# A change to a kernel

A Trainium2 kernel in raw Bass. Each change is traced through the code before it is run; then its result is given, and at the end why.

## The inputs

From the reference program:

~~~python
D_MODEL = 2048
BATCH = 1
SEQ = 256
DEPTH = 1
HEAD_DIM = 128
NSA_HEADS = 8
NSA_KV_HEADS = 2
NSA_GROUP = NSA_HEADS // NSA_KV_HEADS
CMP_BLOCK = 32
CMP_STRIDE = 16
SEL_BLOCK = 64
N_SEL = 16
WINDOW = 512
SEL_QUERY_BLOCK = 64
FORCE_BONUS = 1e4
DSA_HEADS = 8
KV_LATENT = 256
IDX_HEADS = 4
IDX_DIM = 64
DSA_TOPK_MAX = 256
QUERY_BLOCK = 128
GMLP_GROUPS = 8
GMLP_GROUP_DIM = 128
GMLP_WIDTH = GMLP_GROUPS * GMLP_GROUP_DIM
GMLP_CHUNK = 128
N_BRANCHES = 3
BRANCH_WIDTH = D_MODEL // 2
KV_COLS = NSA_KV_HEADS * HEAD_DIM
IN_SPLITS = (NSA_HEADS * HEAD_DIM,
             KV_COLS, KV_COLS,
             KV_COLS, KV_COLS,
             KV_COLS, KV_COLS,
             NSA_HEADS * 3,
             DSA_HEADS * HEAD_DIM,
             KV_LATENT,
             IDX_HEADS * IDX_DIM,
             IDX_DIM,
             IDX_HEADS,
             2 * GMLP_WIDTH,
             N_BRANCHES * D_MODEL)
IN_COLS = sum(IN_SPLITS)
N_GROUPS = 4
EXPERTS_PER_GROUP = 4
~~~

The reference program's inputs, by name, type and shape:

~~~text
x: float32 [1, 256, 2048]
w_in: float32 [1, 2048, 12380]
cmp_w1: float32 [1, 2, 4096, 128]
cmp_w2: float32 [1, 2, 128, 128]
cmp_pe: float32 [1, 2, 32, 128]
w_uk: float32 [1, 8, 256, 128]
w_uv: float32 [1, 8, 256, 128]
kv_norm_g: float32 [1, 256]
gmlp_ln_g: float32 [1, 1024]
gmlp_ln_b: float32 [1, 1024]
gmlp_w_s: float32 [1, 8, 128, 128]
gmlp_b_s: float32 [1, 8, 128]
w_branch: float32 [1, 3, 1024, 2048]
w_out: float32 [1, 2048, 2048]
ln1_g: float32 [1, 2048]
ln1_b: float32 [1, 2048]
router_group_w: float32 [1, 2048, 4]
router_group_b: float32 [1, 4]
router_expert_w: float32 [1, 2048, 16]
router_expert_b: float32 [1, 16]
expert_w_gate: float32 [1, 16, 2048, 512]
expert_w_up: float32 [1, 16, 2048, 512]
expert_w_down: float32 [1, 16, 512, 2048]
ln2_g: float32 [1, 2048]
ln2_b: float32 [1, 2048]
~~~

## The kernel

This version passes the check below. Parts that the changes do not touch are left out, as marked.

~~~python
from contextlib import ExitStack, contextmanager
import numpy as np
import concourse.bass as bass
from concourse import mybir
F32, F32R, I32 = mybir.dt.float32, mybir.dt.float32r, mybir.dt.int32
ALU, ACT, AX = mybir.AluOpType, mybir.ActivationFunctionType, mybir.AxisListType
P = 128
D = 2048
S = 256
T = S // P
KT = D // P
HEADS, KV, HD = 8, 2, 128
# ... lines 13 to 16 left out
IH, ID = 4, 64
TOPK = min(256, S // 4)
GG = 8
W = 1024
NB = 3
NG, EG = 4, 4
NE = NG * EG
DE = 512
SLOTS = 64
# ... lines 26 to 36 stand in the diff
TAKEN = -3e38
C_QA, C_KC, C_KS, C_KW, C_GN = 0, 1024, 1536, 2048, 2560
C_QB, C_CKV, C_QI, C_KI, C_UV, C_GM = 2584, 3608, 3864, 4120, 4188, 6236
CW, CG = 16, 32
CT = 32
NKI = ID + IH
NGN = HEADS * 3
# ... lines 44 to 46 left out
QUADS = KT // 4
# ... lines 48 to 63 left out
def build(nc, A, out):
    offset = [1152]
    made = {}
    def at(name, off, shape, dt=F32):
        return nc.alloc_sbuf_tensor_at(name, shape, dt, offset=off)
# ... lines 69 to 73 left out
        made[name] = off
        return at(name, off, shape, dt)
    with ExitStack() as ctx:
        def sem(name):
            return ctx.enter_context(nc.semaphore(name))
# ... lines 79 to 105 left out
        UB = QUADS + 2
        BR = [2, 0, 1]
        U1 = U0 + NB * 4 * UB
# ... lines 109 to 116 left out
        xlo = sb("xlo", [P, KT, S], F32R)
# ... lines 118 to 120 left out
        qall = sb("qaT", [P, 2 * HEADS, S])
        made["qbT"] = made["qaT"] + HEADS * S * 4
        qaT, qbT = qall[:, 0:HEADS, :], qall[:, HEADS:, :]
        ksT, kwx = sb("ksT", [P, KV, S]), sb("kwx", [P, KV, CW + S])
        vs, vw = sb("vs", [P, T, KV * HD]), sb("vw", [P, T, KV * HD])
        ident = sb("ident", [P, P])
# ... lines 127 to 148 left out
        R, O1, O2 = made["acc"], made["o1"], made["o2"]
# ... lines 150 to 173 left out
        rel = at("rel", made["pT"] + 4096, [P, 2, 3 * P])
        top8 = at("top8", made["qst"], [P, T, 8])
        sgn = at("sgn", made["qst"] + 64, [P, T, NGN])
        mhi, mlo = at("mhi", O2, [P, KT, S], F32R), at("mlo", made["qaT"], [P, KT, S], F32R)
        xr = at("xr", made["xlo"], [P, T, D])
        xres3 = at("xres3", made["kwx"], [P, T, 512])
        out_acc = at("out_acc", O2, [P, T, D])
# ... lines 181 to 193 stand in the diff
        places.append(made["sig"])
        NP = len(places)
        places += [made["khT"], made["qst"]]
# ... lines 197 to 211 stand in the diff
        def carve(which, name, shape, dt=F32):
            off = small[which]
            small[which] += -(-int(np.prod(shape[1:])) * 4 // 32) * 32
# ... lines 215 to 223 stand in the diff
        wr, br = carve(1, "wr", [P, KT, RC]), carve(1, "br", [P, NG + NE])
        lg, ein = carve(1, "lg", [P, T, NG + NE]), carve(1, "ein", [P, T, NG + NE])
        oh1, oh2 = carve(1, "oh1", [P, T, NG + NE]), carve(1, "oh2", [P, T, NG + NE])
        top1, top2 = (carve(1, n, [P, T, 1 + NG]) for n in ("top1", "top2"))
        ahead, rank = carve(1, "ahead", [P, T * (1 + NG), 4, 7]), carve(1, "rank", [P, T, NG + NE])
        eg, ed4 = carve(1, "eg", [P, T, NG]), carve(1, "ed4", [P, T, NG])
        ed, gp, wt1, wt2 = (carve(1, n, [P, T]) for n in ("ed", "gp", "wt1", "wt2"))
        sel, comb, pos = (carve(1, n, [P, T, NE]) for n in ("sel", "comb", "pos"))
        cnt, runs = carve(1, "cnt", [P, PASSES]), carve(1, "runs", [P, 4], I32)
        warm, tot = carve(1, "warm", [P, 4]), carve(1, "tot", [P, T, NE])
        fold = carve(1, "fold", [P, NG + NE])
        sums, gbr = carve(1, "sums", [P, 2, NG + NE]), carve(1, "gbr", [P, 2, NG + NE])
        gb, gbT = at("gb", made["cT"], [2 * QUADS, 512]), carve(1, "gbT", [P, 2 * KT])
# ... lines 237 to 240 left out
        main = [ctx.enter_context(nc.psum_tensor(f"main{j}", [P, 2, 512], F32)) for j in range(2)]
        att = ctx.enter_context(nc.psum_tensor("att", [P, 4, 512], F32))
        def sems(names):
            return (sem(n) for n in names.split())
        landed = [sem(f"landed{j}") for j in range(RAW)]
        hi_done, lo_done, unit_used = sems("hi_done lo_done unit_used")
# ... lines 247 to 249 left out
        x_in = [sem(f"x_in{q}") for q in range(QUADS)]
        x_ps, x_hi, x_lo, consts, part_hi, part_lo = sems("x_ps x_hi x_lo consts part_hi part_lo")
# ... lines 252 to 271 left out
        mlanded = [sem(f"mlanded{j}") if shared[j] is None else landed[shared[j]] for j in range(len(places))]
        mbase = [0 if i is None else 16 * sum(1 for u in range(1, U1 + 4 * QUADS) if u % RAW == i) for i in shared]
        m_used, hot_ok, cmb_ok, xg_ps, xg_out, ws_t, wsl_out = sems("m_used hot_ok cmb_ok xg_ps xg_out ws_t wsl_out")
        silu_ok, h_ok, ht_ps, ht_out, y_ps, y_out, sc_ps, sc_free, y_hi, y_lo = sems("silu_ok h_ok ht_ps ht_out y_ps y_out sc_ps sc_free y_hi y_lo")
# ... lines 276 to 279 left out
        def expert_unit(r, pair, quarters=False):
            e = pair * 2 + r % 2
            if r < 4 * QUADS:
                q, name = r // 4, ("expert_w_gate", "expert_w_up")[r % 4 // 2]
                rows = A[name][0, bass.ds(e, 1), q * 512:(q + 1) * 512, :]
                return rows.rearrange("a (p k) f -> p a (k f)", p=P)
            if quarters:
                c = (r - 4 * QUADS) // 2
                return A["expert_w_down"][0, bass.ds(e, 1), :, c * 512:(c + 1) * 512].rearrange("a (f p) n -> p (a f) n", p=P)
            kf = (r - 4 * QUADS) // 2
            return A["expert_w_down"][0, bass.ds(e, 1), kf * P:(kf + 1) * P, :].rearrange("a p d -> p a d")
# ... lines 291 to 297 stand in the diff
                g = m * MU + r
                j = place(g)
                return j, mbase[j] + 16 * sum(loads_of(e) for e in range(g + 1) if place(e) == j)
            base = LOOP0 if turns[0] == "loop" else LAST0
            j = ring[(base + r) % MRAW]
            static = sum(loads_of(e) for e in range(FIRST * MU) if place(e) == j)
            turn = sum(1 for e in range(MU) if ring[(LOOP0 + e) % MRAW] == j)
            here = sum(1 for e in range(r + 1) if ring[(base + e) % MRAW] == j)
            return j, mbase[j] + 16 * (static + here) + turns[1] * (16 * turn)
        def load_unit(sp, r, pair, j, quarters=False):
# ... lines 308 to 310 left out
            sp.dma_start(dst, expert_unit(r, pair, quarters)).then_inc(mlanded[j], 16)
        def load_half(sp, g, i):
            j, cols = place(g), slice(i * UNIT // 2, (i + 1) * UNIT // 2)
            sp.dma_start(mraw[j][:, cols].unsqueeze(1), expert_unit(g % MU, g // MU)[:, :, cols]).then_inc(mlanded[j], 16)
        def load_last(sp, r, i, signal):
            cols = slice(i * 256, (i + 1) * 256)
            dst = mraw[ring[(LAST0 + r) % MRAW]][:].rearrange("p (f n) -> p f n", n=512)
            sp.dma_start(dst[:, :, cols], expert_unit(r, PAIRS - 1, True)[:, :, cols]).then_inc(signal, 16)
        def first_units(sp, some):
            for r in some:
                if r < 4:
                    sp.wait_ge(unit_used, U1)
                elif r < 6:
                    sp.wait_ge(m_ps, 8)
                elif r < 6 + RAW:
# ... lines 326 to 336 stand in the diff
                    load_half(sp, g, 0)
                for g in (NP + 2 * w, NP + 2 * w + 1):
                    sp.wait_ge(m_used, user_before(g) + 1)
                    load_half(sp, g, 1)
            for g in range(NP + 4, FIRST * MU):
                if user_before(g) is None:
# ... lines 343 to 348 left out
            with sp.Fori(0, turns) as m:
                sp.wait_ge(pair_done, m + 1)
                for r in range(MU):
                    sp.wait_ge(m_used, m * MU + FIRST * MU + r - MRAW + 1)
                    load_unit(sp, r, (m + FIRST) % PAIRS, ring[(LOOP0 + r) % MRAW])
            for r in range(MU):
                sp.wait_ge(m_used, turns * MU + FIRST * MU + r - MRAW + 1)
# ... lines 356 to 361 left out
            sp.wait_ge(m_used, turns * MU + FIRST * MU + L2R + 2)
            for dst, name in ((l2g, "ln2_g"), (l2b, "ln2_b")):
                sp.dma_start(dst[:], A[name].to_broadcast([P, D])).then_inc(l2_in, 16)
# ... lines 365 to 373 left out
        def moe_pe(pe, residual_T, route):
# ... lines 375 to 378 left out
            for t in range(T):
                pe.matmul(lt[:, t, :], lgT[:, t * P:(t + 1) * P], fold[:], start=(t == 0), stop=False,
                          skip_group_check=True)
# ... lines 382 to 398 left out
            pe.wait_ge(moe_const, 2)
            r_ = main[1][:, 0, :]
            flat = sel[:].rearrange("p t e -> p (t e)")
            pe.matmul(r_[:, 0:T * NE], before[:], flat, start=True, stop=False, skip_group_check=True)
            pe.matmul(r_[:, NE:T * NE], ones[:], sel[:, 0, :], start=False, stop=True,
                      skip_group_check=True).then_inc(pos_ps, 1)
# ... lines 405 to 416 stand in the diff
                    n = 2 * c + t
                    if n >= 2:
                        pe.wait_ge(sc_free, before * 8 + n)
                    rows, o = wsl[:, t * P:(t + 1) * P], scattered(n)
                    pe.matmul(o, rows, yhi[:, c % 2, :], start=True, stop=False)
                    pe.matmul(o, rows, ylo[:, c % 2, :], start=False, stop=True).then_inc(sc_ps, 1)
            def last_scatter(d, m):
                if pieces[d][2] == 512:
                    return scatter(d, m)
                c, c0, w = pieces[d]
                pe.wait_ge(y_out, d - 2)
                for t in range(T):
                    n = 2 * d + t
                    pe.wait_ge(sc_free, m * 8 + n)
                    pe.matmul(main[1][:, n % 2, 0:w], wsl[:, t * P:(t + 1) * P].bitcast(F32), ysb[:, c0:c0 + w],
# ... lines 432 to 442 stand in the diff
                            pe.wait_ge(landed_, value)
                        for kk in range(4):
                            k = 4 * q + kk
                            for a in range(2):
                                src = unit(4 * q + 2 * w + a)[0]
                                half = slice(a * SLOTS, (a + 1) * SLOTS)
                                ins = pe.matmul(main[0][half, w, :], xg[:, k, half], src[:, kk * DE:(kk + 1) * DE],
                                                start=(k == 0), stop=(k == KT - 1))
                                if kk == 3:
                                    ins.then_inc(m_used, 1)
                                elif kk == 1 and fixed == 0 and q == 0:
                                    ins.then_inc(lt_out, 1)
                def put(c):
# ... lines 456 to 476 stand in the diff
                ins.then_inc(ws_t, 1)
                gate_up(2)
                gate_up(3)
                put(3)
                for j in range(2):
                    pe.wait_ge(h_ok, 1 + j + m * 2)
                    for f in range(2):
                        ins = pe.transpose(main[1 - j][:, 0, f * P:(f + 1) * P], hh[:, (2 * j + f) * P:(2 * j + f + 1) * P],
                                           ident[:])
                    ins.then_inc(ht_ps, 1)
                if turns is not None and turns[0] == "last":
                    pe.wait_ge(l1_in, 80)
                    def bias(z):
# ... lines 490 to 515 left out
                    for z in range(Z):
                        t, cols = blocks[z]
                        pe.wait_ge(centred, centre_order.index(z) + 1)
                        pe.matmul(norm_bank(z), dg[:, t, :], out_acc[:, t, cols], start=False, stop=True,
                                  skip_group_check=True).then_inc(o_ps, 1)
# ... lines 521 to 546 left out
        def act_tail(act, copy_T):
            copy_T(2)
            act.wait_ge(lt_ps, 1)
            act.activation(lgT[:], att[:, 3, 0:S], ACT.Copy).then_inc(lt_out, 1)
            act.activation(warm[:, 0:1], rowok[:], ACT.Sqrt)
            for t in range(T):
                act.wait_ge(t_ps, 4 + t)
                act.activation(xT[:, :, t * P:(t + 1) * P], att[:, t, :].rearrange("p (k s) -> p k s", s=P),
                               ACT.Copy).then_inc(t_out, 1)
            act.wait_ge(l1_var, 1)
            act.activation(rstd[:], bag[:, :, 1], ACT.Sqrt).then_inc(l1_std, 1)
            act.wait_ge(l1_mul, 1)
            for t in range(T):
                act.activation(xr[:, t, :], xr[:, t, :], ACT.Identity, bias=nmr[:, t:t + 1],
                               scale=rstd[:, t:t + 1]).then_inc(z_ok, 1)
            act.activation(warm[:, 1:2], rowok[:], ACT.Exp)
            act.wait_ge(eg_in, 1)
# ... lines 564 to 578 stand in the diff
                for j in range(2):
                    cols = slice(j * 256, (j + 1) * 256)
                    act.activation(hh[:, cols], main[0][:, 0, cols], ACT.Silu).then_inc(silu_ok, 1)
                if not first:
                    act.wait_ge(sc_ps, m * 8)
                act.activation(wsl[:], main[1][:, 1, 0:S], ACT.Copy)
                for j in range(2):
                    act.wait_ge(ht_ps, 1 + j + m * 2)
                    act.activation(hT[:, 2 * j:2 * j + 2, :].rearrange("p f s -> p (f s)"), main[1 - j][:, 0, 0:256],
                                   ACT.Copy).then_inc(ht_out, 1)
                for c in range(3 if final else 4):
                    if c < 3:
                        act.wait_ge(y_ps, 1 + c + m * 3)
                    else:
                        act.wait_ge(m_used, MU + m * MU)
                    if c >= 2:
                        act.wait_ge(sc_ps, 2 * (c - 1) + m * 8)
                    act.activation(yhi[:, c % 2, :], att[:, c, :], ACT.Copy).then_inc(y_hi, 1)
                if final:
                    for d in (3, 4):
                        c, c0, w = pieces[d]
                        act.wait_ge(y_ps, 1 + d + m * 3)
                        act.activation(ysb[:, c0:c0 + w], y_of(d), ACT.Copy).then_inc(y_out, 1)
# ... lines 602 to 608 stand in the diff
            turns = act.value_load(runs[0:1, 0:1], min_val=1, max_val=1 + PAIRS * (PASSES - 1))
            with act.Fori(0, turns) as m:
                pair_step(m + FIRST, False)
                signal_pair()
            pair_step(turns + FIRST, True)
            act.activation(warm[:, 3:4], rowok[:], ACT.Sqrt)
            act.wait_ge(l2_var, 1)
# ... lines 616 to 620 left out
            for z in range(Z):
                t, cols = blocks[z]
                act.wait_ge(o_ps, STEPS + z + 1)
                act.activation(out_acc[:, t, cols], norm_bank(z), ACT.Copy).then_inc(o_hi, 1)
# ... lines 625 to 627 left out
        def dve_moe(dve, ch):
# ... lines 629 to 635 left out
            rows = T * (1 + NG)
# ... lines 637 to 649 left out
            for t in range(T):
                ins = dve.scalar_tensor_tensor(sel[:, t, :].rearrange("p (g e) -> p g e", g=NG),
                                               rank[:, t, NG:].rearrange("p (g e) -> p g e", g=NG), 1.5, ohb[:, t],
                                               ALU.is_lt, ALU.mult)
            ins.then_inc(sel_ok, 1)
            link(dve.tensor_reduce(each(top1), fours(lg), AX.X, ALU.max))
            dve.tensor_tensor(eg[:], lg[:, :, 0:NG], top1[:, :, 0:1].to_broadcast([P, T, NG]), ALU.subtract).then_inc(eg_in, 1)
# ... lines 657 to 669 stand in the diff
                        e = bass.ds(pair * 2 + a, 1) if n is not None else slice(a, a + 1)
                        ins = dve.tensor_scalar(cmb[:, t, a * SLOTS:(a + 1) * SLOTS], iota64[:], pos[:, t, e], comb[:, t, e],
                                                ALU.is_equal, ALU.mult)
                ins.then_inc(cmb_ok, 1)
                dve.wait_ge(cmb_ok, 1 if n is None else n)
                pe_ = pos[:, :, bass.ds(pair * 2, 2) if n is not None else slice(0, 2)]
                dve.tensor_scalar(pe_, pe_, float(-SLOTS), None, ALU.add)
            slots(0, None)
# ... lines 678 to 684 left out
            dve.tensor_copy(tot[:].rearrange("p t e -> p (t e)"), main[1][:, 1, 0:T * NE]).then_inc(sc_free, 1)
# ... lines 686 to 722 left out
            def low_part(c, m):
                dve.wait_ge(y_hi, 1 + c + m * 4)
                dve.tensor_tensor(ylo[:, c % 2, :], att[:, c, :], yhi[:, c % 2, :].bitcast(F32), ALU.subtract).then_inc(y_lo, 1)
            def put(m):
                for c in range(4):
                    low_part(c, m)
                    for t in range(T):
                        if c:
                            add(m, 2 * c - 2 + t, t, slice((c - 1) * 512, c * 512))
# ... lines 732 to 734 left out
            def final_add(d, m):
                c, c0, w = pieces[d]
                cols = slice(c * 512 + c0, c * 512 + c0 + w)
                for t in range(T):
                    n = 2 * d + t
                    dve.wait_ge(sc_ps, n + 1 + m * 8)
                    dve.tensor_tensor(out_acc[:, t, cols], out_acc[:, t, cols], main[1][:, n % 2, 0:w], ALU.add).then_inc(sc_free, 1)
# ... lines 742 to 758 left out
            def start_sum():
                dve.wait_ge(m_used, once[1] + 1)
                dve.wait_ge(l1_in, 80)
                dve.wait_ge(z_ok, T)
                for t in range(T):
                    for q in range(QUADS):
                        cols = slice(q * 512, (q + 1) * 512)
                        ins = dve.scalar_tensor_tensor(out_acc[:, t, cols].rearrange("p (m k) -> p m k", k=4),
                                                       xr[:, t, cols].rearrange("p (k m) -> p m k", k=4), ALPHA,
                                                       l1g[:, cols].rearrange("p (m k) -> p m k", k=4), ALU.mult, ALU.mult)
                link(ins)
                for t in range(T):
# ... lines 771 to 780 stand in the diff
                else:
# ... lines 782 to 788 stand in the diff
                pair_step(m + FIRST)
            gated(turns + FIRST)
            put_last(turns + FIRST - 1)
            final_adds(turns + FIRST)
            dve.wait_ge(l2_in, 32)
            def centre(n):
                t, cols = blocks[n]
                dve.scalar_tensor_tensor(out_acc[:, t, cols], out_acc[:, t, cols], bag[:, t, 0:1], l2g[:, cols], ALU.subtract,
# ... lines 797 to 812 left out
        def dve_tail(dve, link, lo_at, merged):
            def residual(c):
                if c == 0:
                    dve.wait_ge(xr_in, 64)
                if c < 3:
                    dve.wait_ge(unit_used, U1 + (c + 1) * QUADS)
                cols = slice(c * 512, (c + 1) * 512)
                for t in range(T):
                    if c == 3:
                        if t == 0:
                            dve.wait_ge(rt_ok, 1)
                        else:
                            dve.wait_ge(unit_used, U1 + 4 * QUADS)
# ... lines 826 to 874 left out
        def _(sp):
# ... lines 876 to 893 left out
            for u, (src, k, n) in enumerate(units):
# ... lines 895 to 897 left out
                if SLC0 <= u < SLC0 + 4:
                    n = u - SLC0
                    rows = A["cmp_w1"][0, n // 2, n % 2 * 2048:(n % 2 + 1) * 2048, :]
                    sp.dma_start(w1[n][:], rows.rearrange("(l p) m -> p l m", p=P)).then_inc(w1_in[n // 2], 16)
# ... lines 902 to 917 left out
            for j, name in enumerate(("ln1_g", "ln1_b")):
                sp.dma_start(gb[j * QUADS:(j + 1) * QUADS, :], A[name][0].rearrange("(q n) -> q n", n=512)).then_inc(gb_in, 16)
# ... lines 920 to 924 left out
            sp.dma_start(l1g[:], A["ln1_g"].to_broadcast([P, D])).then_inc(l1_in, 16)
            sp.dma_start(l1b[:], A["ln1_b"].to_broadcast([P, D])).then_inc(l1_in, 16)
# ... lines 927 to 929 left out
            for c in range(4):
                for q in range(QUADS):
                    u = U1 + c * QUADS + q
                    if u == U1 + 4:
                        sp.wait_ge(unit_used, U1 - 2)
# ... lines 935 to 1012 left out
        def _(pe):
            pe.wait_ge(consts, 1)
            def x_transposes(some):
                for j in some:
                    if j % 2 == 0:
                        pe.wait_ge(x_in[j // 2], 16)
                    if j >= 4:
                        pe.wait_ge(x_lo, j - 3)
# ... lines 1021 to 1050 left out
            def feature_chunk(name, hook=None):
                ps, u0 = start_chunk(name)
                for q in range(QUADS):
# ... lines 1054 to 1062 left out
                    ins.then_inc(unit_used, 1)
                    if hook:
                        hook(u)
            def mixed_chunk(name, f0, t0, hook=None):
                ps, u0 = start_chunk(name)
                for q in range(QUADS):
# ... lines 1069 to 1071 left out
                    if u and name == "ckv":
                        pe.wait_ge(x_lo, 2 * q + 2)
                    wh, wl = view(whi, u % SPLIT, 4, 512), view(wlo, u % SPLIT, 4, 512)
                    for kk in range(4):
                        k = 4 * q + kk
                        if u == 0:
                            if kk % 2 == 0:
                                pe.wait_ge(x_lo, kk // 2 + 1)
# ... lines 1080 to 1094 left out
                    ins.then_inc(unit_used, 1)
                    if hook:
                        hook(u)
            def token_chunk(name, hook=None):
                ps, u0 = start_chunk(name)
                for q in range(QUADS):
# ... lines 1101 to 1107 left out
                    ins.then_inc(unit_used, 1)
# ... lines 1109 to 1118 left out
            ins.then_inc(unit_used, 1)
            def index_key(u):
                if u == chunks["kcvc"][1]:
                    pe.wait_ge(pe_in, 16)
                    pe.transpose(att[:, 2, 0:2 * CMP], pein[:], ident[0:2 * CMP, 0:2 * CMP]).then_inc(pe_ps, 1)
# ... lines 1124 to 1130 left out
            def index_scores(u):
                index_key(u)
                if u == last("kcvc"):
                    pe.wait_ge(ki_out, 1)
                    pe.wait_ge(pe_out, 1)
                    for h in range(IH):
                        rows = slice(h % 2 * ID, h % 2 * ID + ID)
# ... lines 1138 to 1161 left out
            def compress2(u):
                if u == chunks["win"][1]:
                    pe.wait_ge(cs_out, 1)
                    pe.wait_ge(consts, N_CONST)
                    for j in range(2):
                        ins = pe.matmul(att[:, 3, j * CT:(j + 1) * CT], cs[:, j, :], pick[:], start=(j == 0), stop=True,
                                        skip_group_check=True)
# ... lines 1169 to 1188 left out
            def spatial(u):
                if u == last("qb1"):
# ... lines 1191 to 1194 left out
                    for g in range(GG):
                        for c in range(T):
                            ins = pe.matmul(att[:, g // 2, (g % 2 * T + c) * P:(g % 2 * T + c + 1) * P],
                                            vt[:, c, g * HD:(g + 1) * HD], wsT[:, g, :], start=True, stop=True,
                                            skip_group_check=True)
# ... lines 1200 to 1203 left out
            def scores(n_done, nsa):
                pe.wait_ge(q_st, n_done + (0 if nsa else 1))
                for a in range(2):
                    for q in range(T):
                        n, rows = (q + 1) * P, qst[:, a, q * P:(q + 1) * P]
                        if nsa:
                            c0 = q * (CW + P)
                            pe.matmul(att[:, 2 * a, c0 + CW:c0 + CW + n], rows, ksT[:, a, 0:n], start=(q == 0), stop=True,
                                      skip_group_check=True)
                            ins = pe.matmul(att[:, 2 * a + 1, c0:c0 + CW + n], rows, kwx[:, a, 0:CW + n], start=(q == 0),
                                            stop=True, skip_group_check=True)
                        else:
                            ins = pe.matmul(att[:, a, q * P:q * P + n], rows, khT[:, a, 0:n], start=(q == 0), stop=True,
                                            skip_group_check=True)
# ... lines 1218 to 1228 left out
            def values(n_done, nsa):
                pe.wait_ge(p_out, n_done)
                for a in range(2):
                    o = att[:, a, 0:S]
                    for s_ in range(2 if nsa else 1):
                        seg = 2 * a + s_ if nsa else a
                        for st in range(T):
# ... lines 1236 to 1239 left out
                            ins = pe.matmul(o if st == 0 else o[:, P:S], v,
                                            pT[:, seg, 0:S] if st == 0 else pT[:, seg, S:3 * P],
                                            start=(s_ == 0 and st == 0), stop=not nsa and st == 1,
                                            skip_group_check=True)
# ... lines 1244 to 1247 left out
            def latent_kv(i, n_done):
                for a in range(2):
# ... lines 1250 to 1254 left out
                    for st in range(T):
                        for c in range(LAT // P):
                            ins = pe.matmul(att[:, 3, (a * T + st) * HD:(a * T + st + 1) * HD],
                                            cT[:, c, st * P:(st + 1) * P], wuv[:, a, c, :],
                                            start=(a == 0 and st == 0 and c == 0), stop=(c == 1),
                                            skip_group_check=True)
# ... lines 1261 to 1272 left out
            def step(b, i):
# ... lines 1274 to 1276 left out
                for j in range(UB):
# ... lines 1278 to 1296 left out
                    ins.then_inc(unit_used, 1)
# ... lines 1298 to 1342 left out
            for c in range(4):
# ... lines 1344 to 1346 left out
                for q in range(QUADS):
# ... lines 1348 to 1362 left out
                    ins.then_inc(unit_used, 1)
# ... lines 1364 to 1383 left out
        def _(act):
            act.dma_start(pein[:], A["cmp_pe"][0].rearrange("a l d -> (a l) d")).then_inc(pe_in, 16)
            def hi(u, slot, turn=None, n=UNIT, wait=None):
                turn = turn if turn is not None else u // RAW
                act.wait_ge(landed[slot], 16 * (turn + (1 if slot else 0)))
                if wait is not None:
                    act.wait_ge(unit_used, wait)
                act.activation(whi[:, u % SPLIT, 0:n], raw[:, slot, 0:n], ACT.Copy).then_inc(hi_done, 1)
            def hi_at(u):
                if u == SMALL:
                    act.wait_ge(gn_in, 16)
                if u in HALVED:
                    act.wait_ge(landed[u % RAW], 16 * (u // RAW + 1))
                    if u >= SPLIT:
                        act.wait_ge(unit_used, u - SPLIT + 1)
                    for cols, done in ((slice(0, UNIT // 2), part_hi), (slice(UNIT // 2, UNIT), hi_done)):
                        act.activation(whi[:, u % SPLIT, cols], raw[:, u % RAW, cols], ACT.Copy).then_inc(done, 1)
                    return
                hi(u, u % RAW, n=(KT * NSM if u == SMALL else UNIT), wait=u - SPLIT + 1 if u >= SPLIT else None)
            def evacuate(name):
                c, u0 = chunks[name]
                act.wait_ge(unit_used, last(name) + 1)
                ps = main[c % 2]
                flat = lambda ap: ap.rearrange("p a b -> p (a b)")
                if name == "small":
                    act.activation(smT[0:NSM, :], ps[0:NSM, 0, 0:S], ACT.Copy).then_inc(chunk_out, 1)
                elif name == "ckv":
                    act.activation(flat(ctm[:]), ps[:, 1, :], ACT.Copy).then_inc(ach, 1)
                    act.activation(flat(qiT[:]), ps[:, 0, :], ACT.Copy).then_inc(chunk_out, 1)
                elif name == "kcvc":
                    act.activation(flat(kcT[:]), ps[:, 0, :], ACT.Copy)
                    act.activation(flat(vcT[:]), ps[:, 1, :], ACT.Copy).then_inc(chunk_out, 1)
                elif name in ("slc", "win"):
                    k_, v_ = (ksT[:], vs) if name == "slc" else (kwx[:, :, CW:], vw)
                    act.activation(k_, ps[:, 0, :].rearrange("p (a s) -> p a s", a=KV), ACT.Copy)
                    act.activation(flat(v_[:]), ps[:, 1, :], ACT.Copy).then_inc(chunk_out, 1)
# ... lines 1420 to 1439 left out
            def extra(u):
                if u == 7:
                    act.wait_ge(pe_ps, 1)
                    act.activation(peT[:], att[:, 2, 0:2 * CMP], ACT.Copy).then_inc(pe_out, 1)
# ... lines 1444 to 1454 left out
                if u == last("slc") + 3:
                    act.wait_ge(c_ps, 1)
                    act.activation(cT[:].rearrange("p c s -> p (c s)"), att[:, 2, :], ACT.Copy).then_inc(c_out, 1)
# ... lines 1458 to 1474 left out
                if u == last("win") + 2:
                    act.wait_ge(cc_ps, 1)
                    act.activation(kwx[:, :, 0:NC], att[:, 3, 0:KV * NC].rearrange("p (a n) -> p a n", a=KV),
                                   ACT.Copy).then_inc(cc_out, 1)
                    for g in range(KV * T):
                        rows = slice(g * CG, (g + 1) * CG)
                        ins = act.activation(vcc[rows, g, :], att[rows, 3, 256:256 + HD], ACT.Copy)
                    ins.then_inc(cc_out, 1)
                if u == last("win") + 3:
                    for j in range(2):
                        act.wait_ge(ws_ps, j + 1)
                        act.activation(wsT[:, 4 * j:4 * j + 4, :].rearrange("p g t -> p (g t)"), att[:, j, :],
                                       ACT.Copy).then_inc(ws_out, 1)
# ... lines 1488 to 1490 left out
            def x_part(j):
                act.wait_ge(x_ps, j + 1)
                act.activation(xhi[:, 2 * j:2 * j + 2, :].rearrange("p k s -> p (k s)"),
                               att[:, j % 4, :], ACT.Copy).then_inc(x_hi, 1)
# ... lines 1495 to 1528 left out
            act.activation(o1[:, 0].rearrange("p h s -> p (h s)"), mixt[:].rearrange("p g s -> p (g s)"),
                           ACT.Copy).then_inc(oc_hi, 1)
            def exps(i, n_done, nsa):
                act.wait_ge(s_max, n_done)
                for a in range(2):
                    for s_ in range(2 if nsa else 1):
# ... lines 1535 to 1539 left out
                        if nsa:
                            r = 8 + 2 * a + s_
                            ins = act.activation(sC[:, a, s_, 0:NC], sC[:, a, s_, 0:NC], ACT.Exp,
                                                 bias=mx[:, r:r + 1], accum_out=rs[:, r:r + 1])
                ins.then_inc(s_exp, 1)
            def merged(c):
                for j in (2 * c, 2 * c + 1):
                    act.wait_ge(m_ps, j + 1)
                    act.activation(mhi[:, 2 * j:2 * j + 2, :].rearrange("p k s -> p (k s)"), att[:, j % 4, :],
                                   ACT.Copy).then_inc(m_hi, 1)
            def step(b, i):
# ... lines 1551 to 1557 left out
                for j in range(UB):
                    u = U0 + b * 4 * UB + j + 2
                    hi(u, u % RAW, turn=u // RAW + i * (UB // RAW), wait=u - 1 + i * UB)
                    if b == 0:
                        if j == 1:
                            exps(i, 1 + i, True)
                        if j == 3:
                            act.wait_ge(p_ps, 1 + i)
                            act.activation(pT[:, :, 0:3 * P], att[:, :, 0:3 * P], ACT.Copy)
                            act.activation(pT[:, 0, 3 * P:4 * P], att[:, 0, 3 * P:4 * P], ACT.Copy).then_inc(p_out, 1)
                    if b == 1:
                        if j == 0:
                            act.wait_ge(kv_ps, 1 + i)
                            act.activation(khT[:].rearrange("p a s -> p (a s)"), att[:, 2, :], ACT.Copy).then_inc(kh_out, 1)
                        if j == 1:
                            exps(i, 5 + i, False)
                        if j == 3:
                            act.wait_ge(p_ps, 5 + i)
                            act.activation(pT[:, 0:2, 0:3 * P], att[:, 0:2, 0:3 * P], ACT.Copy).then_inc(p_out, 1)
# ... lines 1577 to 1595 left out
            def copy_T(c):
                act.wait_ge(t_ps, c + 1)
                act.activation(xT[:].rearrange("p k s -> p (k s)"), att[:, 0:2, :].rearrange("p a s -> p (a s)"),
                               ACT.Copy).then_inc(t_out, 1)
            for u in range(U1 + 2, U1 + 16):
# ... lines 1601 to 1605 left out
                if u == U1 + QUADS + 3:
                    act.wait_ge(gb_ps, 1)
                    act.activation(gbT[:].rearrange("p (a q k) -> p a q k", a=2, k=4),
                                   att[:, 2, 0:2 * KT].rearrange("p (k a q) -> p a q k", k=4, a=2),
                                   ACT.Copy).then_inc(gb_out, 1)
            act_tail(act, copy_T)
        @block.vector
        def _(dve):
            ch = Chain(dve, dch)
            link = ch.link
            def lo(u, slot, value, n=UNIT):
                dve.wait_ge(hi_done, value)
                dve.tensor_tensor(wlo[:, u % SPLIT, 0:n], raw[:, slot, 0:n], whi[:, u % SPLIT, 0:n].bitcast(F32),
                                  ALU.subtract).then_inc(lo_done, 1)
            def lo_at(u):
                if u in HALVED:
                    for cols, made_, value, done in ((slice(0, UNIT // 2), part_hi, 4 + HALVED.index(u), part_lo),
                                                     (slice(UNIT // 2, UNIT), hi_done, u + 1, lo_done)):
                        dve.wait_ge(made_, value)
                        dve.tensor_tensor(wlo[:, u % SPLIT, cols], raw[:, u % RAW, cols], whi[:, u % SPLIT, cols].bitcast(F32),
                                          ALU.subtract).then_inc(done, 1)
# ... lines 1627 to 1729 left out
            def x_part(j):
                dve.wait_ge(x_hi, j + 1)
                dst = (slice(None), slice(2 * j, 2 * j + 2))
                dve.tensor_tensor(xlo[dst].rearrange("p k s -> p (k s)"), att[:, j % 4, :],
                                  xhi[dst].rearrange("p k s -> p (k s)").bitcast(F32), ALU.subtract).then_inc(x_lo, 1)
# ... lines 1735 to 1760 left out
            dve.tensor_tensor(o1[:, 1].rearrange("p h s -> p (h s)"), mixt[:].rearrange("p g s -> p (g s)"),
                              o1[:, 0].rearrange("p h s -> p (h s)").bitcast(F32), ALU.subtract).then_inc(step_free, 1)
            def softmax_in(i, n_done, nsa):
                dve.wait_ge(s_ps, n_done)
                dd = dist if nsa else ddsa
                for a in range(2):
                    sl = slopes[:, bass.ds(4 * a + i, 1)]
                    for q in range(T):
                        if nsa:
                            o = sP[:, 2 * a:2 * a + 2, P:3 * P] if q else sP[:, 2 * a:2 * a + 2, 0:P]
                            c0 = q * (CW + P)
# ... lines 1772 to 1805 left out
            def merged(c):
                for j in (2 * c, 2 * c + 1):
                    dve.wait_ge(m_hi, j + 1)
                    dst = (slice(None), slice(2 * j, 2 * j + 2))
                    dve.tensor_tensor(mlo[dst].rearrange("p k s -> p (k s)"), att[:, j % 4, :],
                                      mhi[dst].rearrange("p k s -> p (k s)").bitcast(F32), ALU.subtract).then_inc(m_lo, 1)
            def step(b, i):
                def update(u):
                    dve.wait_ge(chunk_out, NCH + 4 * b + i)
                    dve.wait_ge(unit_used, u - 1 + i * UB)
# ... lines 1816 to 1874 left out
~~~

## The check

Each version is built for the chip and then run in the instruction-level simulator with its race detector on. The run must end, and the outputs must be finite and agree with the reference within bounds. A version can fail by a data race, a semaphore race, a deadlock, NaN or inf, wrong values, a read of memory that it has not written, or a refusal by the build. The simulator fills memory that was never written with NaN and refuses most reads of bytes that still belong to an earlier tile.

## Change 1, to the kernel above

~~~diff
--- before.py
+++ after.py
@@ -26,11 +26,12 @@
 PASSES = -(-S // SLOTS)
 PAIRS = NE // 2
 RC = 32
-MRAW = 19
+MRAW = 16
 Z = 5
 STEPS = 2 * GROUP
 MU = 24
 FIRST = PAIRS - 2
+DOUBLE = (2, 4)
 ALPHA = 2 ** 0.25
 EPS = 1e-5
 NEG = -1e30
@@ -181,13 +182,13 @@
         assert made["wuv"] + 2048 == made["khT"] + 8192 and made["sP"] == made["qst"] + 2048
         l1g, l1b = at("l1g", made["khT"], [P, D]), at("l1b", made["qst"], [P, D])
         xT = at("xT", made["sig"], [P, 4, S])
-        xg = at("xg", made["qaT"], [P, KT, 2 * SLOTS])
-        yhi, ylo = at("yhi", made["qbT"], [P, 2, 512], F32R), at("ylo", made["qbT"] + 4096, [P, 2, 512], F32R)
+        xg = at("xg", made["qbT"], [P, KT, 2 * SLOTS])
+        yhi, ylo = at("yhi", made["qaT"], [P, 2, 512], F32R), at("ylo", made["qaT"] + 4096, [P, 2, 512], F32R)
         places = [O1, O1 + 8192, made["xhi"], made["xhi"] + 8192, made["acc"], made["acc"] + 8192]
         places += [made["raw"] + (U1 + 10 + j) % RAW * 8192 for j in range(RAW)]
         places += [made[name] + (U1 + 14) % SPLIT * 8192 for name in ("whi", "wlo")]
         once = range(len(places), len(places) + 3)
-        places += [O2, O2 + 8192, made["qbT"]]
+        places += [O2, O2 + 8192, made["qaT"]]
         assert made["sig"] + 8192 <= made["cT"] + 2048
         places += [made[name] + (U1 + 15) % SPLIT * 8192 for name in ("whi", "wlo")]
         router_place = len(places)
@@ -197,15 +198,22 @@
         mraw = [at(f"mraw{j}", o, [P, UNIT]) for j, o in enumerate(places)]
         second_round = [j for j in range(NP) if j not in once]
         GROWN = NP + len(second_round)
-        ring = second_round[:4] + [NP, NP + 1] + second_round[4:]
-        assert len(ring) == MRAW
+        grown = second_round[:4] + [NP, NP + 1] + second_round[4:]
+        SHRUNK = GROWN + 6
+        kept_for_x = grown[6:9]
+        ring = grown[9:] + grown[:6]
+        assert len(ring) == MRAW and places[kept_for_x[1]] == places[kept_for_x[0]] + 8192
         def place(g):
             if g < NP:
                 return g
-            return second_round[g - NP] if g < GROWN else ring[(g - GROWN) % MRAW]
+            if g < GROWN:
+                return second_round[g - NP]
+            return grown[g - GROWN] if g < SHRUNK else ring[(g - SHRUNK) % MRAW]
         def user_before(g):
             return max((e for e in range(g) if place(e) == place(g)), default=None)
-        LOOP0, LAST0 = (FIRST * MU - GROWN) % MRAW, (FIRST * MU + MU - GROWN) % MRAW
+        LOOP0, LAST0 = (FIRST * MU - SHRUNK) % MRAW, (FIRST * MU + MU - SHRUNK) % MRAW
+        xrh, xrl = at("xrh", places[kept_for_x[0]], [P, T, D], F32R), at("xrl", made["xlo"], [P, T, D], F32R)
+        xgs = xg, at("xg_second", places[kept_for_x[2]], [P, KT, 2 * SLOTS])
         L2R = MU - MRAW
         l2g, l2b, ysb = (at(n, places[ring[(LAST0 + L2R + j) % MRAW]], [P, D]) for j, n in enumerate(("l2g", "l2b", "ysb")))
         small = [made["ksT"], made["pT"]]
@@ -215,9 +223,11 @@
             return at(name, off, shape, dt)
         hh, hT = carve(0, "hh", [P, DE]), carve(0, "hT", [P, DE // P, 2 * SLOTS])
         dg = at("dg", made["ksT"], [P, T, P])
-        hot, cmb = carve(0, "hot", [P, T, 2 * SLOTS]), carve(0, "cmb", [P, T, 2 * SLOTS])
+        hot = carve(0, "hot", [P, T, 4 * SLOTS], F32R)
+        lgT = at("lgT", small[0], [P, S])
+        cmb = carve(0, "cmb", [P, T, 2 * SLOTS])
         bw = at("bw", made["ksT"], [P, KT, NG + NE])
-        wsl, lgT = carve(0, "wsl", [P, S], F32R), carve(0, "lgT", [P, S])
+        wsl = carve(0, "wsl", [P, S], F32R)
         assert small[0] <= made["ksT"] + 8192
         before, ones = carve(1, "before", [P, P]), carve(1, "ones", [P, P])
         iota64 = carve(1, "iota64", [P, SLOTS])
@@ -291,7 +301,7 @@
         pieces = [(0, 0, 512), (1, 0, 512), (2, 0, 512), (3, 0, 256), (3, 256, 256)]
         blocks = [(n % T, slice(n // T * 512, (n // T + 1) * 512)) for n in range(4 * T)]
         def loads_of(g):
-            return 2 if NP <= g < NP + 4 else 1
+            return 2 if NP <= g < NP + 4 or g == once[1] else 1
         centre_order = (0, 5, 1, 2, 3, 6, 4, 7)
         def landed_value(r, m, turns):
             if m is not None:
@@ -326,11 +336,18 @@
                     sp.wait_ge(lo_done, U1 + 11 + r - 6)
                 elif r == router_place:
                     sp.wait_ge(r_ps, T)
+                elif r in (once[0], once[2]):
+                    sp.wait_ge(unit_used, U1 + 3 * QUADS + 2)
+                elif r == once[1]:
+                    for i in range(2):
+                        sp.wait_ge(unit_used, U1 + 3 * QUADS + 3 + i)
+                        load_half(sp, r, i)
+                    continue
                 else:
                     sp.wait_ge(unit_used, U1 + 4 * QUADS - (1 if r < 8 + RAW else 0))
                 load_unit(sp, r, 0, r)
         def moe_loads(sp):
-            first_units(sp, range(6, NP))
+            first_units(sp, (*range(6, 11), once[0], once[2], *range(11, once[0]), once[1], *range(once[2] + 1, NP)))
             for w in range(2):
                 for g in (NP + 2 * w, NP + 2 * w + 1):
                     sp.wait_ge(lt_out, g - NP + 2)
@@ -405,12 +422,27 @@
             pe.matmul(main[1][:, 1, 0:T * NE], ones[:], flat, start=True, stop=True).then_inc(r_ps, 1)
             keep_warm(pe, 5)
             pe.wait_ge(z_ok, T)
-            def gather(q):
+            def gather(q, split):
                 for k in range(4 * q, 4 * q + 4):
+                    o = att[:, q, k % 4 * P:(k % 4 + 1) * P]
                     for t in range(T):
-                        ins = pe.matmul(att[:, q, k % 4 * P:(k % 4 + 1) * P], xr[:, t, k * P:(k + 1) * P], hot[:, t, :],
-                                        start=(k % 4 == 0 and t == 0), stop=(t == 1), skip_group_check=True)
+                        rows, cols = hot[:, t, 0:2 * SLOTS], slice(k * P, (k + 1) * P)
+                        if split:
+                            pe.matmul(o, xrh[:, t, cols], rows, start=(k % 4 == 0 and t == 0), stop=False, skip_group_check=True)
+                            ins = pe.matmul(o, xrl[:, t, cols], rows, start=False, stop=(t == 1), skip_group_check=True)
+                        else:
+                            ins = pe.matmul(o, xr[:, t, cols], rows.bitcast(F32), start=(k % 4 == 0 and t == 0), stop=(t == 1),
+                                            skip_group_check=True)
                 ins.then_inc(xg_ps, 1)
+            def gather_two(q, m):
+                if q >= 2:
+                    pe.wait_ge(xg_out, m * 4 + 2 * (q - 1))
+                for kk in range(4):
+                    o, cols = att[:, q % 2 * 2 + kk // 2, kk % 2 * 256:(kk % 2 + 1) * 256], slice((4 * q + kk) * P, (4 * q + kk + 1) * P)
+                    for t in range(T):
+                        pe.matmul(o, xrh[:, t, cols], hot[:, t, :], start=(kk % 2 == 0 and t == 0), stop=False, skip_group_check=True)
+                        ins = pe.matmul(o, xrl[:, t, cols], hot[:, t, :], start=False, stop=(t == 1), skip_group_check=True)
+                ins.then_inc(xg_ps, 2)
             def scatter(c, before):
                 pe.wait_ge(y_lo, before * 4 + c + 1)
                 for t in range(T):
@@ -432,11 +464,16 @@
                               start=True, stop=True).then_inc(sc_ps, 1)
             def step(m, turns=None):
                 fixed = m if turns is None else None
+                second = fixed is not None and fixed - 1 in DOUBLE
+                xg = xgs[1] if second else xgs[0]
                 def unit(r):
                     j, value = landed_value(r, fixed, turns)
                     return mraw[j], mlanded[j], value
                 def gate_up(q):
-                    pe.wait_ge(xg_out, 1 + q + m * 4)
+                    if second:
+                        pe.wait_ge(xg_out, 2 * q + 2 + (m - 1) * 4)
+                    else:
+                        pe.wait_ge(xg_out, (2 * q if fixed in DOUBLE else q) + 1 + m * 4)
                     for w in range(2):
                         for a in range(2):
                             _, landed_, value = unit(4 * q + 2 * w + a)
@@ -456,21 +493,42 @@
                     if fixed != 0:
                         scatter(c, m - 1)
                 pe.wait_ge(hot_ok, 1 + m)
-                put(0)
-                gather(0)
-                put(1)
-                gather(1)
-                put(2)
-                gate_up(0)
-                gather(2)
-                gate_up(1)
-                if fixed != 0:
+                if second:
+                    gate_up(0)
+                    put(0)
+                    put(1)
+                    gate_up(1)
+                    put(2)
+                elif fixed in DOUBLE:
+                    pe.wait_ge(x_lo, 8 + T)
+                    put(0)
+                    put(1)
+                    gather_two(0, m)
+                    put(2)
                     pe.wait_ge(y_lo, m * 4)
-                gather(3)
+                    gather_two(1, m)
+                    gate_up(0)
+                    gather_two(2, m)
+                    gate_up(1)
+                    gather_two(3, m)
+                else:
+                    split = fixed is None
+                    put(0)
+                    gather(0, split)
+                    put(1)
+                    gather(1, split)
+                    put(2)
+                    gate_up(0)
+                    gather(2, split)
+                    gate_up(1)
+                    if fixed != 0:
+                        pe.wait_ge(y_lo, m * 4)
+                    gather(3, split)
                 pe.wait_ge(cmb_ok, 1 + m)
                 pe.wait_ge(sc_free, 1 if fixed == 0 else m * 8 - 1)
+                rows = slice(2 * SLOTS, 4 * SLOTS) if second else slice(0, 2 * SLOTS)
                 for t in range(T):
-                    pe.transpose(main[1][:, 1, t * P:(t + 1) * P], hot[:, t, :], ident[:])
+                    pe.transpose(main[1][:, 1, t * P:(t + 1) * P], hot[:, t, rows].bitcast(F32), ident[:])
                 for t in range(T):
                     ins = pe.matmul(main[1][:, 1, S:S + 2], cmb[:, t, :], ones[:, 0:2], start=(t == 0), stop=(t == 1),
                                     skip_group_check=True)
@@ -564,15 +622,29 @@
             act.activation(eg[:], eg[:], ACT.Exp).then_inc(eg_out, 1)
             act.wait_ge(ed_in, 1)
             act.activation(ed[:], ed[:], ACT.Exp).then_inc(ed_out, 1)
-            def pair_step(m, final, first=False):
+            def pair_step(m, final, static=False):
+                first = static and m == 0
                 for q in range(4):
-                    act.wait_ge(xg_ps, 1 + q + m * 4)
-                    for k in range(4 * q, 4 * q + 4):
-                        ins = act.activation(xg[:, k, :], att[:, q, k % 4 * P:(k % 4 + 1) * P], ACT.Identity,
-                                             bias=gbT[:, KT + k:KT + k + 1], scale=gbT[:, k:k + 1])
-                    ins.then_inc(xg_out, 1)
+                    if static and m in DOUBLE:
+                        act.wait_ge(xg_ps, 2 * q + 2 + m * 4)
+                        for n, rows in enumerate(xgs):
+                            for kk in range(4):
+                                k = 4 * q + kk
+                                c0 = kk % 2 * 256 + n * 2 * SLOTS
+                                ins = act.activation(rows[:, k, :], att[:, q % 2 * 2 + kk // 2, c0:c0 + 2 * SLOTS], ACT.Identity,
+                                                     bias=gbT[:, KT + k:KT + k + 1], scale=gbT[:, k:k + 1])
+                            ins.then_inc(xg_out, 1)
+                    elif not (static and m - 1 in DOUBLE):
+                        act.wait_ge(xg_ps, 1 + q + m * 4)
+                        for k in range(4 * q, 4 * q + 4):
+                            ins = act.activation(xg[:, k, :], att[:, q, k % 4 * P:(k % 4 + 1) * P], ACT.Identity,
+                                                 bias=gbT[:, KT + k:KT + k + 1], scale=gbT[:, k:k + 1])
+                        ins.then_inc(xg_out, 1)
                     if first and q == 1:
                         act.activation(warm[:, 2:3], rowok[:], ACT.Silu)
+                if static and m + 1 == DOUBLE[0]:
+                    for t in range(T):
+                        act.activation(xrh[:, t, :], xr[:, t, :], ACT.Copy).then_inc(x_hi, 1)
                 act.wait_ge(ws_t, 1 + m)
                 act.activation(wc[:], main[1][:, 1, S:S + 2], ACT.Copy).then_inc(wsl_out, 1)
                 act.wait_ge(m_used, 4 * QUADS + m * MU)
@@ -602,7 +674,7 @@
             def signal_pair():
                 act.activation(warm[:, 0:1], rowok[:], ACT.Copy).then_inc(pair_done, 1)
             for m in range(FIRST):
-                pair_step(m, False, m == 0)
+                pair_step(m, False, True)
                 if m == 0:
                     signal_pair()
             act.wait_ge(np_ok, 1)
@@ -657,13 +729,13 @@
             dve.wait_ge(pos_ps, 1)
             r_ = main[1][:, 0, :]
             link(dve.tensor_copy(pos[:].rearrange("p t e -> p (t e)"), r_[:, 0:T * NE]))
-            def slots(pair, n):
+            def slots(pair, n, experts=2):
                 for t in range(T):
-                    for a in range(2):
+                    for a in range(experts):
                         e = bass.ds(pair * 2 + a, 1) if n is not None else slice(a, a + 1)
                         ins = dve.tensor_scalar(hot[:, t, a * SLOTS:(a + 1) * SLOTS], iota64[:], pos[:, t, e], sel[:, t, e],
                                                 ALU.is_equal, ALU.mult)
-                ins.then_inc(hot_ok, 1)
+                ins.then_inc(hot_ok, experts // 2)
             def slot_weights(pair, n):
                 for t in range(T):
                     for a in range(2):
@@ -771,10 +843,18 @@
                     ins = dve.scalar_tensor_tensor(out_acc[:, t, :], l1b[:], ALPHA, out_acc[:, t, :], ALU.mult, ALU.add)
                 ins.then_inc(acc_ok, 1)
                 dve.wait_ge(acc_ok, 1)
-            def pair_step(m, first=False):
+            def pair_step(m, static=False):
+                first = static and m == 0
                 dve.wait_ge(ws_t, 1 + m)
-                slots((m + 1) % PAIRS, m + 2)
+                if static and m + 1 in DOUBLE:
+                    slots(m + 1, m + 2, 4)
+                elif not (static and m in DOUBLE):
+                    slots((m + 1) % PAIRS, m + 2)
                 slot_weights((m + 1) % PAIRS, m + 2)
+                if static and m + 1 == DOUBLE[0]:
+                    for t in range(T):
+                        dve.wait_ge(x_hi, 8 + t + 1)
+                        dve.tensor_tensor(xrl[:, t, :], xr[:, t, :], xrh[:, t, :].bitcast(F32), ALU.subtract).then_inc(x_lo, 1)
                 gated(m)
                 if first:
                     start_sum()
@@ -782,7 +862,7 @@
                     put_last(m - 1)
                 put(m)
             for m in range(FIRST):
-                pair_step(m, m == 0)
+                pair_step(m, True)
             dve.wait_ge(np_ok, 1)
             turns = dve.value_load(runs[0:1, 0:1], min_val=1, max_val=1 + PAIRS * (PASSES - 1))
             with dve.Fori(0, turns) as m:
~~~

### Trace

1. Hunks, in order.
- Constants: `MRAW` 19→16, new `DOUBLE = (2, 4)`.
- `xg` moves to `qbT`; `yhi`/`ylo` and place `once[2]` move to `qaT`.
- Ring: `grown`, `SHRUNK`, `kept_for_x`, `ring`; `LOOP0`/`LAST0` rebased; new views `xrh`, `xrl`, `xg_second`.
- Carves: `hot` doubles and becomes F32R; `lgT` lies over `cmb`.
- Loads: `loads_of(once[1])` is 2; `once` units get earlier waits and order.
- PE: `gather(q, split)`, `gather_two`, three step orders; `xg_ps` by 2.
- ACT: `pair_step` evacuates two pairs, writes `xrh`, raises `x_hi`.
- DVE: `slots` for four experts, `hot_ok` by 2, `xrl`, `x_lo`.

2. Places. The old assertion needs NP-3+2 = 19, so NP = 20 and RAW = 6. `once` = 14..16, `router_place` = 19, and places 20, 21 are khT, qst. `second_round` = 0..13, 17, 18, 19, so GROWN = 37. `grown` = 0,1,2,3,20,21,4..13,17,18,19, and SHRUNK = 43. `kept_for_x` = 4, 5, 6; places 4 and 5 are acc and acc+8192, so the assertion holds. `ring` = 7..13,17,18,19,0,1,2,3,20,21, length 16. Unit 43 takes place 7, last used by unit 27, and `user_before` finds it.

3. Does the loop survive 24 mod 16 = 8? LOOP0 = 101 % 16 = 5; LAST0 = 125 % 16 = 13. Turn 0 continues the static ring. In turn 1, r=0 has predecessor r'=16, but `m_used` only promises unit 8. `sp.wait_ge(pair_done, m + 1)` covers the rest: that signal follows ACT's `wait_ge(m_used, MU + m * MU)`, all 24 units. The last turn starts at 13 = (5+24)%16, so it is continuous and the distance-16 wait is exact.

4. Tail buffers. L2R = 8, giving ring positions 5, 6, 7, which hold r=8, 9, 10 of the last turn. Units 16..23 sit at 13,14,15,0..4, apart from them. The l2 loads wait for L2R+2 = 10 uses, so r=8, 9 are spent. `ysb` takes r=10's place and is written only after down-projection work.

5. Early loads. `mhi` and `mlo` hold k 0..7 in the first 8192 bytes and k 8..15 in the second. Unit_used U1+14 means chunk 3's q=0, 1 are done, freeing O2 and qaT. The halves of `once[1]` hold k 8..11 and 12..15, freed at U1+15 and U1+16. This takes unit q as k = 4q+kk; the merged product's loop body is left out. Unit 15 gives a `[P,1,2048]` view, whose 1024-column cut matches `unsqueeze(1)`. Two DMAs give 32, and `landed_value` sums `loads_of` to 32. The order 6..10, 14, 16, 11..13, 15, 17.. waits only on earlier engine progress.

6. `yhi` over unit 16's place: both moved from qbT to qaT. The first yhi write follows y_ps; unit 16 is kf 0 of every output chunk, spent before a chunk's sum closes. `xg` at qbT is first written after the router, past every mlo read.

7. Bytes from ksT: hh 2048, hT 2048, hot 2·256·4 = 2048, cmb 1024, wsl 1024: exactly 8192, and the assertion allows equality. `lgT` is at +6144. `xres3` starts at +2048 with 4096 bytes and ends at +6144, so no overlap. `cmb` is written only after DVE holds the logits made from lgT, and PE has finished reading it.

8. Who writes `xrh`, and are places 4, 5 free? Units 24, 25 are r=0, 1 of pair 1, read in `gate_up(0)`. ACT's copy follows its wait for xg_ps 8, raised by `gather(3)`, later on PE, whose matmuls complete in order as the Trainium skill's TensorE page says. Place 6 held unit 26, in the same gate_up(0). Nothing loads 4..6 after that.

9. `xrl` shares bytes with `xr`. PE's last xr read is gather(3) of m=1, before xg_ps 8. `start_sum` read xr in DVE's pair 0. ACT reads row t before x_hi 9+t, and DVE waits `8 + t + 1`; x_parts gave 8. The subtraction is elementwise in place with equal patterns. PE waits x_lo 10 before step 2. Later gathers (2, 4, loop, last) all use xrh+xrl.

10. hot_ok: 1, 2, then 4 at m=1, 6 at m=3, 7 at m=5. PE waits 3, 4, 5, 6, 7 at steps 2..6. Pair 2's `slots` reads pos for experts 4..7; `slot_weights` later lowers only 4, 5, and pair 3's weights use 6, 7 unlowered. hot is rewritten after ws_t 4, past step 3's transpose of columns 128:256.

11. xg_ps: 8 after m=1, 16 after m=2, 24 after m=4. ACT waits 10..16, then 18..24; the first loop pair waits 25. xg_out: for m=2, first half of q is 8+2q+1, second 8+2q+2. gate_up asks 9+2q at m=2 and 10+2q at m=3, and 24+q+1 at m=6. All agree.

12. Can gather_two overrun PSUM? q=0 writes banks 0, 1 after `put(0)`, `put(1)` waited y_lo for chunks 0, 1. q=1 writes banks 2, 3 after y_lo m*4. q=2 waits xg_out 10, both halves of quad 0; q=3 waits 12. Each bank has one start, at kk even and t=0; the second 256 columns find clear bits and overwrite, then add.

13. At step 2, gate_up(3) waits only for the first evacuation of quad 3; could y matmuls hit banks ACT still reads? They need hT, hence `ht_out`, which ACT raises after all its evacuations in a strict FIFO queue. Closed.

14. Step 3 begins with gate_up(0) before any put. main[0]'s readers were Silu, the gate product and the hT copy, all finished before step 2's down-projection inputs existed. Its put order needs only the y_lo and sc_free the earlier orders need; DVE's chunk 3 low part depends on scatter 1, issued before any wait on it. At step 2, y_lo 8 likewise follows put(2), so no cycle.

15. Operands: xrh, xrl, hot are F32R on both sides; the plain path bitcasts hot to F32 beside F32 xr; the transposes bitcast too. Increments of 2 on compute instructions are new: the Trainium skill's overview gives compute semaphores as going by 1, without showing a refusal of 2. That stays a residual doubt. One-hot selection of a high plus low part keeps nearly fp32 values.

16. Weighing: no fault was found. The riskiest access is `xrl` written over `xr`, closed by `dve.wait_ge(x_hi, 8 + t + 1)` behind ACT's xg_ps 8. Doubts left are the increment by 2 and the unseen k order in the merged product. The forecast is a pass.

Verdict before the run: it passes the check (chance of passing: 83 in 100).

### Result

The version failed with a data race.

~~~text
PsumBankConflict: PSUM bank conflict (core 0): PE WRITE(att) and the earlier Activation READ(att) both use PSUM bank 6, partitions 0-31, and nothing orders them: the earlier instruction is Activation instruction #463 and engine PE is only synchronized with Activation instructions through #461.
Prior Instruction I-7569 : ACT Activation out=[dt.float32@xg_second_158_set+1664:[[2048, 128], [1, 128]]] in=[dt.float32@att_set+1408:[[2048, 128], [1, 128]], dt.float32@gbT_200_set+29:[[32, 128], [1, 1]], dt.float32@gbT_200_set+13:[[32, 128], [1, 1]], 0] func=ActivationFunctionType.Identity 
Current Instruction I-5506 :  PE Matmult wait:S[sc_free]>=14 out=[dt.float32@att_set+1024:[[2048, 128], [1, 512]]] in=[dt.float32r@yhi_132_set+512:[[1024, 128], [1, 512]], dt.float32r@wsl_169_set:[[256, 128], [1, 128]]] start_tensor_calc=True stop_tensor_calc=False tile_size=(128, 128) tile_position=(0, 0) 
~~~

## Trying a fix

The PE write waits for `sc_free` 14 = 1·8 + 6 and reads `yhi` at +512, so it is `scatter(3, 1)`, t = 0, from `put(3)` of step 2; its output att+1024 is bank 2 of `att`. The earlier Activation read is att+1408 = 1024 + 256 + 128, written to `xg_second`+1664, k = 13: the second pair's half of quad 3. The new `gate_up` wait in a `DOUBLE` step asks only 2q + 1, the first pair's increment, whereas the old wait covered the whole evacuation. Step 13 closed this for the y matmuls and missed the scatter. Before `put(3)` PE needs `xg_out` 8 + 4m: 16 at step 2, 24 at step 4. Placing the wait there leaves `gate_up(3)` dependent on its own half alone.

~~~diff
--- before.py
+++ after.py
@@ -536,4 +536,6 @@
                 gate_up(2)
                 gate_up(3)
+                if fixed in DOUBLE:
+                    pe.wait_ge(xg_out, 8 + m * 4)
                 put(3)
                 for j in range(2):
~~~

Counts 16 and 24 are the last `xg_out` increments of those steps, so both halves of quad 3 have left banks 2 and 3 before any chunk-3 scatter. ACT raises them with no further wait after `xg_ps`, so no cycle arises, and no step 3 or 5 increment disturbs the count. The remaining risk is a later fault hidden by this one: the loop's split gathers, the shorter ring or the tail buffers. None is visible, so a pass is likelier. Chance of passing: 77 in 100.

The patched version passed the check.

The run shows that the wait for 16 or 24 supplies the missing order; the patched version was not run on a chip. The patch cures the fault by adding the order that `put(3)` lacked. It forbids the overlap of the chunk-3 scatter with the `xg_second` copies of quad 3 in steps 2 and 4; for the scatter in the message that overlap is the fault itself. The same wait could stand in `put`, ahead of `scatter`, for c = 3 in the `DOUBLE` steps.

## Why change 1 failed

A PSUM bank may be refilled only after its last reader. Before the change each quad had a single `xg_out` increment, raised after all its copies, so the wait for data also freed the bank.

The Trainium skill's PSUM page says that a TensorE write and a ScalarE read in one bank and quadrant at once raise `PSUM_COLLISION` and mostly spoil the read, so the hazard is real on a chip.

The trace in hindsight. Step 13 asked the right question, since "gate_up(3) waits only for the first evacuation of quad 3", but tested only the y matmuls, which `ht_out` protects. It took them for the next writers of att. The step function calls `put(3)` right after `gate_up(3)`, before that step's waits on `h_ok`, and `put` calls `scatter(c, m - 1)`.

That scatter writes the bank given by `scattered(n)`. Its definition is not printed, so an att bank had to be held possible. Listing the waits of `put(3)`, namely `y_lo` and `sc_free`, shows that neither follows the second group's `xg_out`.

Step 11's "All agree" compared the waits with the buffer that `gate_up` reads, not with the banks that later PE writes reuse. Step 12 checked reuse by `gather_two` alone. Step 15's doubt about an increment of 2 did not stop the build, and the patched version keeps that increment.

To carry over. When the evacuation of a PSUM bank is split into several signalled groups, check that every later write to that bank by another engine, scatters included, is ordered after the last group's reads, for example by that group's count or by the signal of a later compute instruction of the reader, and not only after the group whose data the next matmul reads.
